# A change to a kernel

A Trainium2 kernel in raw Bass for eight cores. Each change is traced through the code before it is run; then its result is given, and at the end why.

## The inputs

From the reference program:

~~~python
D_MODEL = 2048
BATCH = 4
SEQ = 2048
DEPTH = 1
DEC_BATCH = 8
DEC_SEQ = 8
PAST_LEN = 16384
PAGE_SIZE = 128
N_HEADS_A = 8
HEAD_DIM = 128
D_ATTN = N_HEADS_A * HEAD_DIM
D_CONV = D_MODEL - D_ATTN
CONV_WIDTH = 31
DILATED_PATTERNS = ((128, 1), (512, 4), (2048, 16))
MAX_WINDOW = max(w for w, _ in DILATED_PATTERNS)
BAND_BLOCK = 128
D_FF = 4 * D_MODEL
D_IN = 3 * D_ATTN + 2 * D_CONV
LN_EPS = 1e-5
DN_ALPHA = (2 * DEPTH) ** 0.25
DN_BETA = (8 * DEPTH) ** -0.25
ATTN_SCALE = HEAD_DIM ** -0.5
kernel_name = 'hymba_dilated_attn_conformer_conv_decode_step'
def setup_inputs(seed: int = 0) -> dict:
    key = jax.random.key(seed)
    ks = jax.random.split(key, 18)
    n_buf = min(MAX_WINDOW, PAST_LEN)
    nrm = lambda k, shape, scale: jax.random.normal(k, shape, jnp.float32) * scale
    return {
        'x_prompt': nrm(ks[0], (BATCH, SEQ, D_MODEL), 1.0),
        'x_sample': nrm(ks[1], (DEC_BATCH, DEC_SEQ, D_MODEL), 1.0),
        'cache_k': nrm(ks[2], (DEPTH, DEC_BATCH, n_buf, N_HEADS_A, HEAD_DIM), 1.0),
        'cache_v': nrm(ks[3], (DEPTH, DEC_BATCH, n_buf, N_HEADS_A, HEAD_DIM), 1.0),
        'state_conv': nrm(ks[4], (DEPTH, DEC_BATCH, CONV_WIDTH - 1, D_CONV), 0.5),
        'w_in': nrm(ks[5], (DEPTH, D_MODEL, D_IN), D_MODEL ** -0.5),
        'w_dw': nrm(ks[6], (DEPTH, CONV_WIDTH, D_CONV), CONV_WIDTH ** -0.5),
        'b_dw': nrm(ks[7], (DEPTH, D_CONV), 0.02),
        'ln_conv_g': 1.0 + nrm(ks[8], (DEPTH, D_CONV), 0.02),
        'ln_conv_b': nrm(ks[9], (DEPTH, D_CONV), 0.02),
        'w_out': nrm(ks[10], (DEPTH, D_ATTN + D_CONV, D_MODEL), (D_ATTN + D_CONV) ** -0.5 * DN_BETA),
        'ln1_g': 1.0 + nrm(ks[11], (DEPTH, D_MODEL), 0.02),
        'ln1_b': nrm(ks[12], (DEPTH, D_MODEL), 0.02),
        'w_up': nrm(ks[13], (DEPTH, D_MODEL, D_FF), D_MODEL ** -0.5),
        'w_down': nrm(ks[14], (DEPTH, D_FF, D_MODEL), D_FF ** -0.5 * DN_BETA),
        'ln2_g': 1.0 + nrm(ks[15], (DEPTH, D_MODEL), 0.02),
        'ln2_b': nrm(ks[16], (DEPTH, D_MODEL), 0.02),
    }
~~~

## The kernel

This version passes the check below. Parts that the changes do not touch are left out, as marked.

~~~python
import numpy as np
import concourse.bass as bass
import concourse.mybir as mybir
from concourse.bass_utils import run_bass_kernel_spmd
F32 = mybir.dt.float32
BF16 = mybir.dt.bfloat16
AF = mybir.ActivationFunctionType
ALU = mybir.AluOpType
D = 2048
NP = 1024
NS = 8
NT = NP + NS
# ... lines 13 to 16 left out
SCALE = float(128.0 ** -0.5)
NX = 1064
CE = 1062
KG, GG, AG, VG, QG = 8, 32, 24, 16, 0
XT3 = [(0, 352), (352, 352), (704, 360)]
# ... lines 22 to 30 stand in the diff
KV_OF = [3, 2, 0, 1, 4, 3, 2, 0]
WO_SLOT = [8, 9, 12, 13, 3, 2, 0, 1, 10, 11, 6, 7, 4, 5, 14, 15]
class Marks:
    def __init__(self, nc, known):
        self.nc, self.known = nc, known
# ... lines 36 to 40 left out
    def up(self, name, *event, by=1):
        self.count[name] = self.count.get(name, 0) + by
        self.table[(name,) + event] = self.count[name]
        return self.sem(name), by
    def up16(self, name, *event):
        return self.up(name, *event, by=16)
    def at(self, name, *event):
        return 1 if self.known is None else self.known[(name,) + event]
# ... lines 49 to 51 left out
    def wait_ge(self, name, *event):
        value = self.marks.at(name, *event)
        if self.seen.get(name, 0) < value:
            self.seen[name] = value
            self.h.wait_ge(self.marks.sem(name), value)
# ... lines 57 to 67 left out
def att_order():
# ... lines 69 to 73 left out
    for n in range(len(items) + 3):
# ... lines 75 to 97 left out
        if n in wo_at:
            steps.append(("wo", wo, n))
            wo += 1
        while later and later[0][0] <= n:
            steps.append(later.pop(0)[1])
    return steps + [x[1] for x in later]
HALF = 516
# ... lines 105 to 112 stand in the diff
TEMPS = ("C21", "C22", "C11", "C12")
def weight_order():
    order = [("up0", 0, p) for p in range(4)] + [("U", 1, 0)] + [("D", 0, i) for i in range(4)]
    for b in range(1, 7):
# ... lines 117 to 137 left out
def back_order():
    steps, todo = [], []
# ... lines 140 to 144 left out
    def drain(n):
        for _ in range(min(n, len(todo))):
            steps.append(todo.pop(0))
# ... lines 148 to 150 left out
    for st in range(20):
        for t, dc in ((1, st), (2, st - 4)):
            if 0 <= dc < 16:
                steps.append(("out", t, dc))
                xr_load()
                if t == 2 and dc in (1, 3, 5, 13):
                    steps.append(("wp", (1, 3, 5, 13).index(dc)))
        if st == 0:
            steps.append(("stat", 0))
            todo += norm_order(0)
        elif st == 17:
            drain(99)
# ... lines 163 to 169 stand in the diff
            p, fc = i // 2, i // 2 + 4 * (i % 2)
            steps.append(("up0", fc, t))
            if t == 0:
                if i == 1:
                    drain(99)
                    steps.append(("stat", 2))
                    todo += norm_order(2)
                drain(4)
                if i == 7:
                    drain(99)
# ... lines 180 to 220 left out
    def norm_step(n_norm, n_out):
        drain(n_norm)
# ... lines 223 to 273 left out
        for ti in range(3):
# ... lines 275 to 298 left out
def _build(nc, M):
    def din(name, shape):
        return nc.dram_tensor(name, list(shape), F32, kind="ExternalInput").ap()
# ... lines 302 to 304 left out
    xoA_d = din("xoA", [128, 16, XA])
    xoB_d = din("xoB", [128, 16, NX - XA])
    xc_d = din("xc", [128, 16, NP])
    winP_d = din("winP", [40, 128, 2048])
    winF_d = din("winF", [128, 4 * 2048])
    woutP_d = din("woutP", [16, 128, 2048])
# ... lines 311 to 318 stand in the diff
    ckT_d = din("ckT", [1024, 2048])
    ck_d = din("ck", [2048, 1024])
    cv_d = din("cv", [2048, 1024])
    cvP_d = din("cvP", [8, 128, 2048])
    scT_d = din("scT", [1024, 30])
    sc_d = din("sc", [30, 1024])
# ... lines 325 to 341 left out
    def at(name, off, shape, dt):
        return nc.alloc_sbuf_tensor_at(name, list(shape), dt, offset=off).ap()
    XC = region(33280)
# ... lines 345 to 347 left out
    CV = region(36256)
    SL = region(24576)
    TMP = region(11392)
# ... lines 351 to 353 left out
    def small(name, shape, dt, nbytes):
        t = at(name, so[0], shape, dt)
        so[0] += (nbytes + 31) // 32 * 32
        return t
    ident_b = small("ident_b", [128, 128], BF16, 256)
    ones_f = small("ones_f", [128, 128], F32, 512)
    ones_b = small("ones_b", [128, 128], BF16, 256)
    pch = small("pch_s", [128, 8, 34], F32, 1088)
    u32 = small("u32", [128, 8, 38], F32, 1216)
    KsT = small("KsT", [128, 8, 8], BF16, 128)
# ... lines 364 to 370 stand in the diff
    lnA = small("lnA", [128, 2, 16], F32, 128)
    eps_c = small("eps_c", [128, 1], F32, 4)
    assert so[0] <= SM + 7744, so[0] - SM
    psum = nc.alloc_psum_tensor("psum", [128, 8 * 512], F32).ap()
    banks = [psum[:, i * 512:(i + 1) * 512] for i in range(8)]
    slots = at("slots", SL, [128, 6, 16, 128], BF16)
    xo = at("xo_s", XO, [128, 16, NX], BF16)
    xc = at("xc_s", XC, [128, 16, NP], BF16)
    u_ext = at("u_ext", CV + 18784, [128, 8, 1092], BF16)
    cacc = at("cacc", CV, [128, 8, CE], F32)
    sig = [at("sig%d" % i, TMP + i * 1440, [128, 360], F32) for i in range(4)]
# ... lines 382 to 395 stand in the diff
    v16 = [at("v16_%d" % i, CV + i * 8192, [128, 16, 256], BF16) for i in range(2)]
    EP = [at("EP%d" % i, TMP + i * 1024, [128, 512], BF16) for i in range(6)]
    R_ = at("R_", TMP + 6144, [128, 512], F32)
    qc = [at("qc%d" % i, TMP + 8192 + i * 1024, [128, 512], BF16) for i in range(2)]
    ao_s = at("ao_s", TMP + 10240, [8, 512], BF16)
# ... lines 401 to 421 left out
    FB = front_banks()
# ... lines 423 to 426 left out
    S_BANK = {}
    for kind, *key in ATT:
        if kind in ("S", "sS", "sO", "sT"):
            S_BANK[(kind, key[0])] = len(S_BANK) % 4
# ... lines 431 to 438 stand in the diff
        return slots[:, sl, :, :]
    def pool_front(pool):
        def w_load(k):
            sl = WSLOT[k]
# ... lines 443 to 445 left out
            pool.h.dma_start(out=w_view(sl), in_=winP_d[WSEQ[k]].rearrange("p (c n) -> p c n", c=16)) \
                .then_inc(*M.up16("w%d" % sl, k))
        for g, (c0, c1) in enumerate(FIRST):
            src = winF_d[:, c0 * 512:c1 * 512].rearrange("p (k n) -> p k n", k=4)
            pool.h.dma_start(out=slots[:, 0:4, c0:c1, :].rearrange("p k c n -> p k (c n)"), in_=src) \
                .then_inc(*M.up16("first%d" % g, "w"))
            pool.h.dma_start(out=xo[:, c0:c1, 0:XA], in_=xoA_d[:, c0:c1, :]).then_inc(*M.up16("first%d" % g, "x"))
        for i in range(4):
            pool.h.dma_start(out=xo[:, 4 * i:4 * i + 4, XA:NX], in_=xoB_d[:, 4 * i:4 * i + 4, :]) \
                .then_inc(*M.up16("second%d" % i, 0))
        for k in range(4, 6):
            w_load(k)
        pool.h.dma_start(out=u_ext[:, :, 1054:1084], in_=scT_d.rearrange("(c p) j -> p c j", p=128)) \
# ... lines 459 to 465 stand in the diff
            if ch in (2, 3):
                hf = ch - 2
                pool.h.dma_start(out=xc[:, 8 * hf:8 * hf + 8, :], in_=xc_d[:, 8 * hf:8 * hf + 8, :]) \
                    .then_inc(*M.up16("xc%d" % hf, 0))
# ... lines 470 to 474 left out
        for h in range(4):
            w_load(36 + h)
            if h == 1:
# ... lines 478 to 480 left out
                pool.h.dma_start(out=masks, in_=mask_d).then_inc(*M.up16("mask", 0))
    def sample_load(pool, h):
# ... lines 483 to 488 left out
        pool.h.dma_start(out=kc[i], in_=ckT_d[h * 128:(h + 1) * 128, :]).then_inc(*M.up16("kv%d" % i, h, 0))
        pool.h.dma_start(out=vc[i][:, :, 0:128], in_=cvP_d[h].rearrange("p (t d) -> p t d", t=16)) \
            .then_inc(*M.up16("kv%d" % i, h))
    def pool_att(pool):
        for h in range(4):
            sample_load(pool, h)
        for kind, *key in ATT:
# ... lines 496 to 500 left out
            elif kind == "wo":
                k, n = key
                pool.wait_ge("em", n)
                if k == 0:
                    pool.wait_ge("silu", 2, 7)
# ... lines 506 to 513 left out
                pool.h.dma_start(out=wo[WO_SLOT[k]], in_=woutP_d[k]).then_inc(*M.up16("wo%d" % WO_SLOT[k], "wo", k))
        pool.wait_ge("att", "pv", N_OF[(7, 1, 5)])
        pool.wait_ge("em", N_OF[(7, 1, 5)])
        pool.wait_ge("qc", 7, 1)
        for k in range(10, 16):
            pool.h.dma_start(out=wo[WO_SLOT[k]], in_=woutP_d[k]).then_inc(*M.up16("wo%d" % WO_SLOT[k], "wo", k))
    def cache_copies(sp, i):
        for dst, src in ((ks_d, ck_d), (vs_d, cv_d)):
            sp.h.dma_start(out=dst[i * 255:(i + 1) * 255, :], in_=src[8 + i * 255:8 + (i + 1) * 255, :]) \
                .then_inc(*M.up16("copy", "last"))
        if i == 0:
            sp.h.dma_start(out=convs_d[0:22, :], in_=sc_d[8:30, :]).then_inc(*M.up16("copy", "last"))
    def sp_front(sp):
        sp.h.dma_start(out=pch, in_=pch_d).then_inc(*M.up16("pch", 0))
        sp.h.dma_start(out=lnT, in_=lnT_d).then_inc(*M.up16("lnT", 0))
        sp.wait_ge("u", 7, 2)
        sp.h.dma_start(out=convT_d, in_=u32).then_inc(*M.up16("convT", "last"))
        for h in range(8):
            for t, (t0, n) in enumerate(T3):
                ki = (3 * h + t) % 4
                sp.wait_ge("kc", h, t, 1)
                sp.h.dma_start(out=koutT_d[h * 128:(h + 1) * 128, t0:t0 + n], in_=kst[ki][:, :n]) \
                    .then_inc(*M.up16("kst%d" % ki, 3 * h + t))
# ... lines 537 to 540 left out
        for hp in range(4):
            for tt in range(8, 17):
# ... lines 543 to 549 left out
                sp.h.dma_start(out=od, in_=vst[vi][:rows, :]).then_inc(*M.up16("vst%d" % vi, 9 * hp + tt - 8))
                if tt == 15:
                    sp.h.dma_start(out=vscr_v[:, :, hp * 256:hp * 256 + 256], in_=VN[:, :, hp * 256:hp * 256 + 256]) \
                        .then_inc(*M.up16("vscr%d" % hp, 0))
        for vi in range(4):
            M.up("vst%d" % vi, "last", by=0)
    def v16_load(sp, hp):
        sp.wait_ge("vscr%d" % hp, 0)
        if hp < 2:
            sp.wait_ge("silu", 2, 7)
        else:
            sp.wait_ge("att", "pv", N_OF[(2 * hp - 3, 1, 5)])
        sp.h.dma_start(out=v16[hp % 2], in_=vscr_g[:, :, hp * 256:hp * 256 + 256]).then_inc(*M.up16("v16_%d" % (hp % 2), hp))
    def xr_load(sp, k):
# ... lines 564 to 566 left out
        t0, n = LT[t]
        sp.h.dma_start(out=xr[k % 5][:, :n], in_=xTP_d[dc][:, t0:t0 + n]).then_inc(*M.up16("xr%d" % (k % 5), k))
# ... lines 569 to 577 left out
    def pe_front(pe):
# ... lines 579 to 582 left out
        def group(out, pairs, event):
            n = len(pairs)
            for i, (l, r) in enumerate(pairs):
                mm = pe.h.matmul(out, l, r, start=(i == 0), stop=(i == n - 1))
            mm.then_inc(*M.up("pj", *event))
        for hf in range(2):
            for c in range(16):
# ... lines 590 to 593 left out
                for ch in range(2):
                    for x in "ga":
                        for ti in (2 * hf, 2 * hf + 1):
# ... lines 597 to 600 left out
                            mm = pe.h.matmul(ps(b, n), slots[:, 2 * ch + (x == "g"), c, :], xo[:, c, t0:t0 + n],
                                             start=(c == 0), stop=(c == 15))
                            if c == 15:
                                mm.then_inc(*M.up("pj", "gl", ch, ti, x))
                                held[b] = ("sg" if x == "g" else "u", ch, ti)
        for ch in range(2, 8):
# ... lines 607 to 630 left out
        for hp in range(4):
# ... lines 632 to 634 left out
            for tt in range(17):
# ... lines 636 to 641 left out
                    xs = [xo[:, c, 32 + (tt - 8) * 128:32 + (tt - 8) * 128 + rows] for c in range(16)]
                group(ps(b, 256, rows).rearrange("p (a n) -> p a n", a=2),
                      [(xs[c], slots[:, s0:s0 + 2, c, :]) for c in range(16)], ("v", hp, tt))
                held[b] = ("vc", hp, tt, 1 if tt >= 8 else 0)
# ... lines 646 to 652 stand in the diff
                held[b] = ("qt", h, ti)
                if (h, ti) == (3, 0):
                    for q, (t0_, n_) in enumerate(CT3):
                        for x, (src, done, freed) in enumerate(((S1, ("s1", 7, q), "cm"), (Q1, ("q1", 7, q), "cv"))):
                            b = FB[("st", q, x)]
# ... lines 658 to 664 left out
    def pe_att(pe, held):
# ... lines 666 to 668 left out
        for kind, *key in ATT:
            if kind == "S":
                n, h, f, b = key
                bi = S_BANK[("S", n)]
                bk = banks[bi]
                take(bi)
                pe.wait_ge("qt", h, 2)
                pe.wait_ge("kc", h, 4, 0)
# ... lines 677 to 691 stand in the diff
                n, h, f, b = key
                ob, db = 4 + f, 6 + f
                e = EP[n % 6]
                pe.wait_ge("em", n)
                if b == 0:
# ... lines 697 to 724 stand in the diff
                bi = S_BANK[("sS", h)]
                take(bi)
                pe.wait_ge("kv%d" % KV_OF[h], h)
                pe.wait_ge("qt", h, 2)
# ... lines 729 to 746 left out
            elif kind == "sT":
# ... lines 748 to 751 left out
                pe.wait_ge("ident", 0)
                trv = banks[bi].bitcast(BF16)
                for hh in range(4):
                    mm = pe.h.transpose(trv[:, hh * 8:(hh + 1) * 8], ao_s[0:8, hh * 128:(hh + 1) * 128], ident_b[0:8, 0:8])
                mm.then_inc(*M.up("att", "sT", h))
                held[bi] = ("oAs", h)
        return held
    def act_front(act):
        csq_of = {}
        def square(ch, q):
# ... lines 762 to 771 left out
            if i >= 2:
                act.wait_ge("q1", *csq_of[i - 2])
            act.h.activation(out=csq[i % 2][:, :n], in_=cacc[:, ch, t0:t0 + n], func=AF.Square) \
                .then_inc(*M.up("sq", ch, q))
# ... lines 776 to 784 stand in the diff
            t0, n = gl_tiles(ch)[ti]
            act.wait_ge("pj", "gl", ch, ti, "g")
            if ch < 2:
                if ti >= 2:
# ... lines 789 to 795 left out
        for h in range(8):
            for t, (t0, n) in enumerate(T3):
                b, ki, nk = FB[("k", h, t)], (3 * h + t) % 4, min(n, NP - t0)
                act.wait_ge("pj", "k", h, t)
                act.h.copy(out=KT[:, h, NP + t0:NP + t0 + nk], in_=ps(b, nk)).then_inc(*M.up("kc", h, t, 0))
# ... lines 801 to 804 left out
                act.h.copy(out=kst[ki][:, :n], in_=ps(b, n)).then_inc(*M.up("kc", h, t, 1))
                if t == 2:
                    act.h.copy(out=KsT[:, h, 0:8], in_=banks[b][:, nk:n]).then_inc(*M.up("kc", h, t, 2))
# ... lines 808 to 814 left out
        act.h.copy(out=u6c, in_=u_ext[:, 6, :]).then_inc(*M.up("u6c", 0))
        for hp in range(4):
            for tt in range(17):
                b, rows, g = FB[("v", hp, tt)], 128 if tt < 16 else 8, hp * 17 + tt
                act.wait_ge("pj", "v", hp, tt)
                if tt < 16:
                    act.h.copy(out=VN[:, tt, hp * 256:hp * 256 + 256], in_=ps(b, 256)).then_inc(*M.up("vc", hp, tt, 0))
                else:
                    act.wait_ge("ms", 3)
                    act.h.copy(out=Vs_new[0:8, 2 * hp:2 * hp + 2, 0:128],
                               in_=ps(b, 256, 8).rearrange("p (a n) -> p a n", a=2)).then_inc(*M.up("vc", hp, tt, 0))
                if tt >= 8:
                    i = 9 * hp + tt - 8
                    if i >= 4:
                        act.wait_ge("vst%d" % (i % 4), i - 4)
                    act.h.copy(out=vst[i % 4][:rows, :], in_=ps(b, 256, rows)).then_inc(*M.up("vc", hp, tt, 1))
                if 21 <= g < 39:
# ... lines 832 to 841 stand in the diff
                if k == 9:
                    for q, (c0, cn) in enumerate(CT3):
                        act.wait_ge("pj", "st", q, 0)
                        act.h.mul(out=S1[:, c0:c0 + cn], in_=ps(FB[("st", q, 0)], cn), mul=1.0 / 1024.0) \
                            .then_inc(*M.up("cm", q))
                    for q, (c0, cn) in enumerate(CT3):
# ... lines 848 to 850 left out
                        act.h.activation(out=v, in_=v, func=AF.Ln, bias=eps_c[:, 0:1]).then_inc(*M.up("cl", q))
                        act.wait_ge("cl", q)
                        act.h.activation(out=v, in_=v, func=AF.Exp, scale=-0.5).then_inc(*M.up("cr", q))
# ... lines 854 to 857 left out
    def act_att(act):
        for kind, *key in ATT:
# ... lines 860 to 868 left out
            elif kind == "norm":
# ... lines 870 to 873 left out
                act.h.activation(out=R_, in_=banks[6 + f], func=AF.Ln).then_inc(*M.up("lnd", h, f))
                act.wait_ge("lnd", h, f)
                act.h.activation(out=R_, in_=R_, func=AF.Exp, scale=-1.0).then_inc(*M.up("rd", h, f))
# ... lines 877 to 892 left out
    def dve_front(dve):
        taps = list(CONV)
        def tap(ch, j):
            o = cacc[:, ch, :]
            i_ = u6c[:, j:j + CE] if ch == 6 else u_ext[:, ch, j:j + CE]
            if j == 0:
                dve.wait_ge("pch", 0)
# ... lines 900 to 909 left out
                dve.h.tensor_scalar(out=o, in0=i_, scalar1=pch[:, ch, 0:1], scalar2=pch[:, ch, 31:32],
                                    op0=ALU.mult, op1=ALU.add).then_inc(*M.up("tap", ch, j))
# ... lines 912 to 919 left out
        def sum_piece(ch, q):
# ... lines 921 to 926 left out
            dve.h.tensor_tensor(out=S1[:, t0:t0 + n], in0=cacc[:, 0, t0:t0 + n] if ch == 1 else S1[:, t0:t0 + n],
                                in1=cacc[:, ch, t0:t0 + n], op=ALU.add).then_inc(*M.up("s1", ch, q))
# ... lines 929 to 941 left out
        dve.h.memset(ones_b, 1.0).then_inc(*M.up("ms", 1))
        dve.h.memset(eps_c, EPS).then_inc(*M.up("ms", 2))
        dve.h.memset(Vs_new[:, :, 128:129], 1.0).then_inc(*M.up("ms", 3))
        for ch, ti in GL:
# ... lines 946 to 971 left out
        for ch in (6, 7):
# ... lines 973 to 977 left out
        for q, (t0, n) in enumerate(CT3):
# ... lines 979 to 989 left out
        for q, (t0, n) in enumerate(CT3):
# ... lines 991 to 999 left out
        for i in (3, 2, 0, 1, 4):
            if i == 3:
                dve.wait_ge("pj", "q", 6, 2)
            elif i == 2:
                dve.wait_ge("silu", 2, 7)
# ... lines 1005 to 1010 left out
    def dve_att(dve):
        for kind, *key in ATT:
            if kind == "S":
                n, h, f, b = key
                if b == 0:
# ... lines 1016 to 1026 stand in the diff
                dve.wait_ge("att", "pv", N_OF[(h, f, 5)])
                dve.wait_ge("rd", h, f)
                dve.h.tensor_tensor(out=oA[f][:, h, 0:512], in0=banks[4 + f], in1=R_, op=ALU.mult) \
                    .then_inc(*M.up("oA", h, f))
            elif kind == "sS":
# ... lines 1032 to 1034 left out
                dve.wait_ge("msam", 0)
# ... lines 1036 to 1038 left out
            elif kind == "sO":
# ... lines 1040 to 1048 left out
                dve.h.tensor_scalar(out=ao_s[0:8, (h % 4) * 128:(h % 4 + 1) * 128], in0=o[0:8, 0:128],
                                    scalar1=rc[h % 4][0:8, 0:1], scalar2=None, op0=ALU.mult).then_inc(*M.up("ao", h))
# ... lines 1051 to 1095 left out
    def pool_back(pool):
# ... lines 1097 to 1102 left out
        for kind, *key in BACK:
# ... lines 1104 to 1111 left out
            elif kind == "wp":
                s, = key
                buf, name = w_buf(s)
                if s < 4:
                    pool.wait_ge("bk", "out", 2, (1, 3, 5, 13)[s])
# ... lines 1117 to 1122 left out
                pool.h.dma_start(out=buf, in_=src.rearrange("p (q n) -> p q n", q=4)).then_inc(*M.up16(name, "w", s))
# ... lines 1124 to 1138 left out
    def sp_back(sp):
        for kind, *key in BACK:
            if kind == "xr":
                xr_load(sp, key[0])
            elif kind == "hsave":
                i, = key
                sp.wait_ge("hT", 2 * i, 15)
                sp.wait_ge("pad", 0)
                sp.h.dma_start(out=hscr_d[i], in_=(cB[0] if i == 0 else oA[1]).rearrange("p c n -> p (c n)")) \
                    .then_inc(*M.up16("hsave%d" % i, 0))
            elif kind == "hload":
                sp.wait_ge("bk", "Ux", 6, 3, "M6")
                for i in range(2):
                    sp.wait_ge("hsave%d" % i, 0)
                    sp.h.dma_start(out=(cB[0] if i == 0 else oA[1]).rearrange("p c n -> p (c n)"), in_=hscr_d[i]) \
                        .then_inc(*M.up16("hload%d" % i, 0))
            elif kind == "copy":
                i, b = key
                sp.wait_ge("bk", "dn", b, 3, 2)
                cache_copies(sp, i)
            elif kind == "y":
# ... lines 1160 to 1162 left out
                sp.h.dma_start(out=yT_d[c * 128:(c + 1) * 128, t0:t0 + n], in_=acc[:, c, t0:t0 + n]) \
                    .then_inc(*M.up16("yout", "last"))
# ... lines 1165 to 1168 left out
        sp.wait_ge("copy", "last")
        sp.wait_ge("yout", "last")
    def pe_back(pe, held):
# ... lines 1172 to 1178 left out
        def wide(bank, terms, event):
            n = len(terms)
            for i, (w, x) in enumerate(terms):
                pe.h.matmul(banks[bank][:, 256:512], w, x[:, 0:256], start=(i == 0), stop=(i == n - 1))
                mm = pe.h.matmul(banks[bank + 1][:, 0:HALF - 256], w, x[:, 256:HALF], start=(i == 0), stop=(i == n - 1))
            mm.then_inc(*M.up("bk", *event))
        def narrow(out, terms):
            n = len(terms)
            for i, (w, x) in enumerate(terms):
                mm = pe.h.matmul(out, w, x, start=(i == 0), stop=(i == n - 1))
# ... lines 1189 to 1202 left out
        for step in BACK:
            kind, key = step[0], step[1:]
            if kind == "out":
# ... lines 1206 to 1211 left out
                pe.wait_ge("silu", 2, 7)
# ... lines 1213 to 1218 left out
                else:
                    narrow(ps(b, n), terms).then_inc(*M.up("bk", *step))
                hold(b, nb, ("acc",) + step)
            elif kind == "up0":
# ... lines 1223 to 1227 left out
                pe.wait_ge("hT", 2 * t, 15)
# ... lines 1229 to 1232 left out
            elif kind == "Ux":
# ... lines 1234 to 1237 left out
                pe.wait_ge("hT", 2, 15)
# ... lines 1239 to 1243 left out
            elif kind == "dn":
# ... lines 1245 to 1253 left out
                for p in range(4):
                    for q in ("C11", "C12", "C21", "C22"):
                        pe.wait_ge("hid", blk, p, q)
                    for f2 in range(2):
                        mm = pe.h.matmul(ps(b, n), w[:, (1, 0, 3, 2)[2 * h2 + f2], j % 2, p, :],
                                         hid[(4 * blk + p) % 5][:, f2, t0:t0 + n], start=(k == 0), stop=(k == 7))
                        k += 1
                mm.then_inc(*M.up("bk", *step))
                hold(b, 1, ("acc",) + step)
            elif kind == "up7":
# ... lines 1264 to 1272 left out
                for f in range(2):
                    x0, x1 = max(n0, f * HALF), min(n0 + n, (f + 1) * HALF)
                    if x0 < x1:
                        mm = narrow(banks[b][:, x0 - n0:x1 - n0],
# ... lines 1277 to 1293 left out
            elif kind == "peS":
# ... lines 1295 to 1299 left out
                mm = pe.h.matmul(ps(6, n), ones2, acc[:, DC7[i], t0:t0 + n], start=(i == 0), stop=(i == 15))
# ... lines 1301 to 1321 left out
    def act_back(act):
        for step in BACK:
# ... lines 1324 to 1348 left out
            elif kind == "hT":
# ... lines 1350 to 1353 left out
                act.h.activation(out=(oA if c < 8 else cB)[f][:, c % 8, t0 - f * HALF:t0 + n - f * HALF],
                                 in_=acc[:, c, t0:t0 + n], func=AF.Identity, scale=lnT[:, 0, c:c + 1], bias=lnT[:, 1, c:c + 1]) \
                    .then_inc(*M.up("hT", t, c))
            elif kind == "up0":
# ... lines 1358 to 1360 left out
                act.wait_ge("bk", *step)
# ... lines 1362 to 1367 left out
            elif kind == "cp":
                b, p, x = key
                act.wait_ge("bk", "Ux", b, p, x)
                act.wait_ge(*temp_before(b, p, COPY[x]))
                act.h.copy(out=temp_of(b, p, COPY[x]), in_=two(BB[("Ux", b, p, x)][0])).then_inc(*M.up("cp", *key))
# ... lines 1373 to 1384 left out
            elif kind == "up7":
# ... lines 1386 to 1388 left out
                act.wait_ge("bk", *step)
# ... lines 1390 to 1406 left out
            elif kind == "y":
# ... lines 1408 to 1411 left out
                act.h.activation(out=a, in_=a, func=AF.Identity, scale=lnT[:, 2, c:c + 1],
                                 bias=lnT[:, 3, c:c + 1]).then_inc(*M.up("y", t, c))
    def dve_back(dve):
# ... lines 1415 to 1424 left out
        dve.h.memset(oA[1][:, :, HALF:ROW], 0.0).then_inc(*M.up("pad", 0))
        for step in BACK:
            kind, key = step[0], step[1:]
            if kind == "out":
# ... lines 1429 to 1432 left out
                dve.wait_ge("bk", *step)
# ... lines 1434 to 1440 left out
            elif kind in ("stat", "statL"):
# ... lines 1442 to 1444 left out
                dve.h.tensor_tensor(out=v[:, :n], in0=S[:, :n], in1=S[:, :n], op=ALU.mult).then_inc(*M.up("ssq", kind, t))
                dve.wait_ge("ssq", kind, t)
                dve.wait_ge("bk", kind, t, 1)
                dve.h.scalar_tensor_tensor(out=v[:, :n], in0=stat_out(kind, t, 1), scalar=1.0 / D, in1=v[:, :n],
                                           op0=ALU.mult, op1=ALU.subtract).then_inc(*M.up("var", kind, t))
# ... lines 1450 to 1464 left out
            elif kind == "hsum":
                x, = key
                dve.wait_ge("hT", 2, 15)
# ... lines 1468 to 1474 left out
                elif x == "TC":
                    dve.wait_ge("bk", "up0", 7, 0)
# ... lines 1477 to 1479 left out
                else:
                    dve.wait_ge("bk", "up0", 7, 1)
# ... lines 1482 to 1493 left out
            elif kind == "uc":
# ... lines 1495 to 1506 left out
                elif x == "k":
                    dve.wait_ge("bk", "Ux", b, p, "M1")
                    dve.wait_ge("ud", b, p, "a")
                    ins = dve.h.tensor_tensor(out=C22, in0=M1, in1=C22, op=ALU.subtract)
                elif x == "g":
                    dve.wait_ge("bk", "Ux", b, p, "M1")
                    dve.wait_ge("ud", b, p, "a")
                    ins = dve.h.tensor_tensor(out=C11, in0=M1, in1=C11, op=ALU.add)
                elif x == "b":
                    dve.wait_ge("bk", "Ux", b, p, "M3")
                    dve.wait_ge("ud", b, p, "g5")
                    ins = dve.h.tensor_tensor(out=C12, in0=M3, in1=C12, op=ALU.add)
                elif x == "k3":
                    dve.wait_ge("bk", "Ux", b, p, "M3")
                    dve.wait_ge("ud", b, p, "k")
                    ins = dve.h.tensor_tensor(out=C22, in0=C22, in1=M3, op=ALU.add)
                elif x == "g7":
                    dve.wait_ge("bk", "Ux", b, p, "M7")
                    dve.wait_ge("ud", b, p, "g5")
                    ins = dve.h.tensor_tensor(out=C11, in0=C11, in1=M7, op=ALU.subtract)
                else:
                    dve.wait_ge("bk", "Ux", b, p, "M6")
# ... lines 1529 to 1531 left out
            elif kind == "dn":
# ... lines 1533 to 1535 left out
                dve.wait_ge("bk", *step)
                if blk == 0:
                    dve.wait_ge("hT", 2, 15)
# ... lines 1539 to 1548 left out
            elif kind == "dn7":
# ... lines 1550 to 1552 left out
                dve.wait_ge("bk", *step)
# ... lines 1554 to 1579 left out
        sp_front(sp)
        sp_att(sp)
        sp_back(sp)
    gpsimd_program()
    tensor_program()
# ... lines 1585 to 1591 stand in the diff
    dn = w_down.reshape(8, 2, 4, 128, 2, 4, 2, 128).transpose(0, 5, 3, 4, 1, 6, 2, 7)
    dn = np.stack([dn[:, :, :, 0, 1], dn[:, :, :, 0, 0], dn[:, :, :, 1, 1], dn[:, :, :, 1, 0]], axis=3)
    return np.ascontiguousarray(up).reshape(32, 128, 4096), np.ascontiguousarray(dn).reshape(32, 128, 4096)
def _mult(delta):
    delta = np.asarray(delta)
    m = ((delta >= 0) & (delta <= 128)).astype(np.float32)
    m += ((delta >= 0) & (delta <= 512) & (delta % 4 == 0)).astype(np.float32)
    m += ((delta >= 0) & (delta <= 2048) & (delta % 16 == 0)).astype(np.float32)
    return m
def _mult14(delta):
    delta = np.asarray(delta)
# ... lines 1603 to 1626 stand in the diff
    q = np.arange(8)[None, :]
    for j in range(16):
        msam[:, j, :] = _mult(2048 + q - (j * 128 + p))
    msam[:, 16, :] = _mult(q - p) * (p < 8)
    return msam.reshape(128, -1)
def kernel(x_prompt, x_sample, cache_k, cache_v, state_conv, w_in, w_dw, b_dw, ln_conv_g, ln_conv_b,
# ... lines 1633 to 1637 left out
    pc = np.concatenate([f(w_dw)[0].T, f(b_dw)[0][:, None], f(ln_conv_g)[0][:, None], f(ln_conv_b)[0][:, None]],
                        axis=1)
    pch = np.ascontiguousarray(pc.reshape(8, 128, 34).transpose(1, 0, 2))
    woutP = np.ascontiguousarray(w_out0.reshape(16, 128, 16, 128).transpose(2, 1, 0, 3)).reshape(16, 128, 2048)
# ... lines 1642 to 1648 stand in the diff
    tile_x = lambda a: np.ascontiguousarray(a.T.reshape(16, 128, -1).transpose(1, 0, 2))
    ident = np.eye(128, dtype=np.float32)
    in_maps = []
    for c in range(8):
        b, half = c // 2, c % 2
# ... lines 1654 to 1656 left out
        xTP = np.ascontiguousarray(xres[ORDER].T.reshape(16, 128, NT))
        ctx = x_prompt[b, 0:NP] if half == 1 else np.zeros((NP, D), np.float32)
        xo = tile_x(np.concatenate([ctx[NP - 32:], xres], axis=0))
        ck = cache_k[0, c].reshape(2048, 1024)
        cv = cache_v[0, c].reshape(2048, 1024)
# ... lines 1662 to 1668 stand in the diff
        ))
    nc = build_program()
    res = run_bass_kernel_spmd(nc, in_maps, core_ids=list(range(8)))
    R = res.results
    y_prompt = np.zeros((4, 2048, D), np.float32)
# ... lines 1674 to 1680 left out
    for c in range(8):
        b, half = c // 2, c % 2
# ... lines 1683 to 1699 left out
~~~

## The check

Each version is built for the chip and then run in the instruction-level simulator with its race detector on. The run must end, and the outputs must be finite and agree with the reference within bounds. A version can fail by a data race, a semaphore race, a deadlock, NaN or inf, wrong values, a read of memory that it has not written, or a refusal by the build. The simulator fills memory that was never written with NaN and refuses most reads of bytes that still belong to an earlier tile.

## Change 1, to the kernel above

~~~diff
--- before.py
+++ after.py
@@ -22,9 +22,13 @@
 XA = 536
 XT4 = [(0, 264), (264, 272), (536, 264), (800, 264)]
 FIRST = [(0, 4), (4, 8), (8, 12), (12, 14), (14, 16)]
-CT3 = [(0, 354), (354, 354), (708, 354)]
+CT3 = [(0, 352), (352, 352), (704, 358)]
+Q3 = [(0, 352), (352, 352), (704, 328)]
 T3 = [(0, 344), (344, 344), (688, 344)]
-SEGS = [[(0, 0, 4)], [(-1, 0, 4)], [(-2, 0, 3), (3, 3, 4)], [(-4, 0, 1), (1, 1, 4)], [(-3, 0, 2), (2, 2, 4)]]
+SEGS = [[(0, 0, 5), (5, 5, 8)], [(-1, 0, 4), (4, 4, 8)], [(-2, 0, 3), (3, 3, 8)],
+        [(-3, 0, 2), (2, 2, 7), (7, 7, 8)], [(-4, 0, 1), (1, 1, 6), (6, 6, 8)]]
+STRIP = [5, 1, 2, 3, 4]
+MW = 13 * 64
 WSEQ = [g + ch for ch in range(8) for g in (AG, GG)] + [KG + h for h in range(8)] + [VG + h for h in range(8)] \
     + [QG + h for h in range(8)]
 WSLOT = [k % 6 for k in range(24)] + [0, 1, 2, 3, 0, 1, 2, 3] * 2
@@ -105,8 +109,6 @@
 ROW = 520
 LT = [(0, 516), (516, 344), (860, 172)]
 TL = [(0, 392), (392, 344), (736, 184), (920, 112)]
-SILU_PIECES = [[(0, 354, 0, 0)], [(354, 512, 0, 354), (512, 708, 1, 0)],
-               [(708, 1024, 1, 196), (1054, 1058, 0, 512), (1058, 1062, 1, 512)]]
 DC7 = [dc for i in range(4) for dc in (2 * i, 2 * i + 1, 2 * i + 8, 2 * i + 9)]
 PRODUCT = {"M2": ("X2", "B11"), "M4": ("A22", "TC"), "M1": ("X1", "TA"), "M5": ("X5", "B22"), "M3": ("A11", "TB"),
            "M7": ("X7", "TE"), "M6": ("X6", "TD")}
@@ -163,7 +165,7 @@
             steps.append(("stat", 1))
             todo += norm_order(1)
         else:
-            drain(2 if todo and todo[0][0] == "hT" else 1)
+            drain(2)
     steps.append(("hsave", 0))
     for t in range(2):
         for i in range(8):
@@ -311,8 +313,7 @@
     wupP_d = din("wupP", [32, 128, 4096])
     wdnP_d = din("wdnP", [32, 128, 4096])
     pch_d = din("pch", [128, 8, 34])
-    mask_d = din("mask", [128, 7, 512])
-    val_d = din("val", [128, 2, 128])
+    mask_d = din("mask", [128, 2 * MW + 512])
     msam_d = din("msam", [128, 17 * 8])
     ident_d = din("ident", [128, 128])
     lnT_d = din("lnT", [128, 4, 16])
@@ -364,7 +365,6 @@
     Vs_new = small("Vs_new", [8, 8, 129], BF16, 2064)
     msam = small("msam_s", [128, 17 * 8], BF16, 272)
     Es = [small("Es%d" % i, [128, 144], BF16, 288) for i in range(2)]
-    val = small("val_s", [128, 2, 128], BF16, 512)
     rc = [small("rc%d" % i, [128, 1], F32, 4) for i in range(4)]
     so[0] = SM + 7200
     lnT = small("lnT_s", [128, 4, 16], F32, 256)
@@ -382,14 +382,15 @@
     kst = [at("kst%d" % i, TMP + i * 1376, [128, 344], F32) for i in range(4)]
     S1 = at("S1", TMP + 5696, [128, CE], F32)
     Q1 = at("Q1", TMP + 1440, [128, CE], F32)
-    csq = [at("csq%d" % i, TMP + i * 9952, [128, 354], F32) for i in range(2)]
+    csq = [at("csq%d" % i, TMP + i * 9952, [128, 358], F32) for i in range(2)]
     KT = at("KT", KTO, [128, 8, 2048], BF16)
     VN = at("VN", VNO, [128, 16, 1024], BF16)
     vst = [at("vst%d" % i, SL + 16384 + i * 1024, [128, 256], F32) for i in range(4)]
     u6c = at("u6c", SL + 20480, [128, 1092], BF16)
-    masks = at("masks", SL + 16448, [128, 7, 512], BF16)
+    masks = at("masks", SL + 16448, [128, 2 * MW + 512], BF16)
     QT = at("QT", XC, [128, 8, NT], BF16)
-    cB = [at("cB%d" % i, XC + 16640 + i * 8320, [128, 8, ROW], BF16) for i in range(2)]
+    cB_both = at("cB", XC + 16640, [128, 2, 8, ROW], BF16)
+    cB = [cB_both[:, f] for f in range(2)]
     kv_off = [XO + 16640, XO + 24896, CV + 25152, SL, SL + 8224]
     kc = [at("kc%d" % i, o, [128, 2048], BF16) for i, o in enumerate(kv_off)]
     vc = [at("vc%d" % i, o + 4096, [128, 16, 129], BF16) for i, o in enumerate(kv_off)]
@@ -431,8 +432,14 @@
     N_OF = {tuple(s[2:]): s[1] for s in ATT if s[0] == "S"}
     def ps(bank, n, p=128):
         return banks[bank][:p, :n]
-    def cls(ap):
-        return ap.rearrange("p (x r) -> p r x", r=16)
+    def cls(ap, r=16):
+        return ap.rearrange("p (x r) -> p r x", r=r)
+    def by_half(ap):
+        return ap.rearrange("p (x f r) -> p x f r", f=2, r=8)
+    def mask_of(b, f):
+        if b == 5:
+            return masks[:, 2 * MW:2 * MW + 512]
+        return masks[:, f * MW + 64 * STRIP[b]:f * MW + 64 * STRIP[b] + 512]
     def sig_of(ch, ti):
         return sig[2 * ch + ti % 2 if ch < 2 else ti]
     def w_view(sl):
@@ -459,7 +466,6 @@
             .then_inc(*M.up16("ust", 0))
         pool.h.dma_start(out=ident_b, in_=ident_d).then_inc(*M.up16("ident", 0))
         pool.h.dma_start(out=msam, in_=msam_d).then_inc(*M.up16("msam", 0))
-        pool.h.dma_start(out=val, in_=val_d).then_inc(*M.up16("val", 0))
         for ch in range(8):
             w_load(6 + 2 * ch)
             w_load(7 + 2 * ch)
@@ -646,7 +652,7 @@
         for h in range(8):
             sl = WSLOT[32 + h]
             pe.wait_ge("w%d" % sl, 32 + h)
-            for ti, (t0, n) in enumerate(T3):
+            for ti, (t0, n) in enumerate(Q3):
                 b = FB[("q", h, ti)]
                 take(b)
                 group(ps(b, n), [(slots[:, sl, c, :], xo[:, c, 32 + t0:32 + t0 + n]) for c in range(16)], ("q", h, ti))
@@ -677,15 +683,15 @@
                 if b < 5:
                     qv = QT[:, h, f * 512:(f + 1) * 512]
                     for rel, i0, i1 in SEGS[b]:
-                        j = 8 + 4 * f + rel
-                        mm = pe.h.matmul(bk[:, i0 * 128:i1 * 128], KT[:, h, j * 128:(j + 1) * 128],
-                                         qv[:, i0 * 128:i1 * 128], start=True, stop=True)
+                        j = 8 + rel
+                        mm = pe.h.matmul(bk[:, i0 * 64:i1 * 64], KT[:, h, j * 128:(j + 1) * 128],
+                                         qv[:, i0 * 64:i1 * 64], start=True, stop=True)
                 else:
                     kv = cls(KT[:, h, :])
                     pe.wait_ge("qc", h, f)
-                    for r in range(16):
-                        mm = pe.h.matmul(bk[:, r * 32:(r + 1) * 32], kv[:, r, :],
-                                         qc[f][:, r * 32:(r + 1) * 32], start=True, stop=True)
+                    for r in range(8):
+                        mm = pe.h.matmul(bk[:, r * 64:(r + 1) * 64], kv[:, 8 * f + r, :],
+                                         qc[f][:, r * 64:(r + 1) * 64], start=True, stop=True)
                 mm.then_inc(*M.up("att", "s", n))
                 held[bi] = ("ep", n)
             elif kind == "PV":
@@ -697,28 +703,23 @@
                     take(ob)
                     take(db)
                     pe.wait_ge("ms", 1)
-                    pe.wait_ge("val", 0)
                     pe.wait_ge("vc", h // 2, 15, 1)
                 if b == 5:
-                    pe.h.matmul(cls(banks[db]), val[:, 1, :], e.rearrange("p (r x) -> p r x", r=16),
+                    pe.h.matmul(cls(banks[db], 8), ones_b, e.rearrange("p (r x) -> p r x", r=8),
                                 start=False, stop=True).then_inc(*M.up("att", "dn", n))
                     pe.wait_ge("v16_%d" % (h // 2 % 2), h // 2)
-                    for r in range(16):
-                        mm = pe.h.matmul(cls(banks[ob])[:, r, :], v16[h // 2 % 2][:, r, h % 2 * 128:(h % 2 + 1) * 128],
-                                         e[:, r * 32:(r + 1) * 32], start=False, stop=(r == 15))
+                    for r in range(8):
+                        mm = pe.h.matmul(cls(banks[ob], 8)[:, r, :],
+                                         v16[h // 2 % 2][:, 8 * f + r, h % 2 * 128:(h % 2 + 1) * 128],
+                                         e[:, r * 64:(r + 1) * 64], start=False, stop=(r == 7))
                     held[ob] = ("oA", h, f)
                     held[db] = ("lnd", h, f)
                 else:
-                    if f == 1 or b == 0:
-                        pe.h.matmul(banks[db], ones_b, e, start=(b == 0), stop=False)
-                    else:
-                        for rel, i0, i1 in SEGS[b]:
-                            pe.h.matmul(banks[db][:, i0 * 128:i1 * 128], val[:, 0, :] if rel < 0 else ones_b,
-                                        e[:, i0 * 128:i1 * 128], start=False, stop=False)
+                    pe.h.matmul(banks[db], ones_b, e, start=(b == 0), stop=False)
                     for rel, i0, i1 in SEGS[b]:
-                        j = 8 + 4 * f + rel
-                        mm = pe.h.matmul(banks[ob][:, i0 * 128:i1 * 128], VN[:, j, h * 128:(h + 1) * 128],
-                                         e[:, i0 * 128:i1 * 128], start=(b == 0), stop=False)
+                        j = 8 + rel
+                        mm = pe.h.matmul(banks[ob][:, i0 * 64:i1 * 64], VN[:, j, h * 128:(h + 1) * 128],
+                                         e[:, i0 * 64:i1 * 64], start=(b == 0 and i0 == 0), stop=False)
                 mm.then_inc(*M.up("att", "pv", n))
             elif kind == "sS":
                 h = key[0]
@@ -776,9 +777,14 @@
         def silu(q, ch):
             t0, n = CT3[q]
             act.wait_ge("cn", q, "m", ch // 4)
-            for a0, a1, f, o0 in SILU_PIECES[q]:
-                act.h.activation(out=cB[f][:, ch, o0:o0 + a1 - a0], in_=cacc[:, ch, a0:a1], func=AF.Silu,
-                                 bias=pch[:, ch, 33:34], scale=pch[:, ch, 32:33]).then_inc(*M.up("silu", q, ch))
+            n = min(n, NP - t0)
+            pieces = [(cB_both[:, :, ch, t0 // 2:(t0 + n) // 2].rearrange("p f (x r) -> p x f r", r=8),
+                       by_half(cacc[:, ch, t0:t0 + n]))]
+            if q == 2:
+                pieces.append((cB_both[:, :, ch, 512:HALF], cacc[:, ch, CE - NS:CE].rearrange("p (f s) -> p f s", f=2)))
+            for o, i_ in pieces:
+                act.h.activation(out=o, in_=i_, func=AF.Silu, bias=pch[:, ch, 33:34], scale=pch[:, ch, 32:33]) \
+                    .then_inc(*M.up("silu", q, ch))
         act.wait_ge("lnT", 0)
         act.h.mul(out=lnA, in_=lnT[:, 0:2, :], mul=ALPHA).then_inc(*M.up("lnA", 0))
         for ch, ti in GL:
@@ -832,10 +838,13 @@
                     square((g - 21) // 3, (g - 21) % 3)
         order = [(q, ch) for q in range(3) for ch in range(8)]
         for h in range(8):
-            for ti, (t0, n) in enumerate(T3):
-                k = 3 * h + ti
+            for ti, (t0, n) in enumerate(Q3):
+                k, b, nk = 3 * h + ti, FB[("q", h, ti)], min(n, NP - t0)
                 act.wait_ge("pj", "q", h, ti)
-                act.h.copy(out=QT[:, h, t0:t0 + n], in_=ps(FB[("q", h, ti)], n)).then_inc(*M.up("qt", h, ti))
+                act.h.copy(out=QT[:, h, 0:NP].rearrange("p (f x r) -> p x f r", f=2, r=8)[:, t0 // 16:(t0 + nk) // 16],
+                           in_=by_half(ps(b, nk))).then_inc(*M.up("qt", h, ti))
+                if nk < n:
+                    act.h.copy(out=QT[:, h, NP:NT], in_=banks[b][:, nk:n]).then_inc(*M.up("qt", h, ti))
                 if k in (6, 7, 8):
                     square(6, k - 6)
                     square(7, k - 6)
@@ -1016,11 +1025,11 @@
                     dve.wait_ge("qt", h, 2)
                     if h:
                         dve.wait_ge("att", "s", N_OF[(h - 1, f, 5)])
-                    dve.h.tensor_copy(out=qc[f].rearrange("p (r x) -> p r x", r=16),
-                                      in_=cls(QT[:, h, f * 512:(f + 1) * 512])).then_inc(*M.up("qc", h, f))
+                    dve.h.tensor_copy(out=qc[f].rearrange("p (r x) -> p r x", r=8),
+                                      in_=cls(QT[:, h, f * 512:(f + 1) * 512], 8)).then_inc(*M.up("qc", h, f))
                 dve.wait_ge("mask", 0)
                 dve.wait_ge("ep", n)
-                dve.h.tensor_tensor(out=EP[n % 6], in0=EP[n % 6], in1=masks[:, b if b < 5 else 5 + f, :], op=ALU.mult) \
+                dve.h.tensor_tensor(out=EP[n % 6], in0=EP[n % 6], in1=mask_of(b, f), op=ALU.mult) \
                     .then_inc(*M.up("em", n))
             elif kind == "norm":
                 h, f = key
@@ -1585,7 +1594,8 @@
     scalar_program()
     vector_program()
     sync_program()
-ORDER = np.concatenate([np.arange(512), NP + np.arange(4), 512 + np.arange(512), NP + 4 + np.arange(4)])
+ORDER = np.concatenate([a for f in range(2) for a in
+                        ((16 * np.arange(64)[:, None] + 8 * f + np.arange(8)).reshape(-1), NP + 4 * f + np.arange(4))])
 def _quadrants(w_up, w_down):
     up = w_up.reshape(2, 8, 128, 8, 2, 4, 128).transpose(3, 5, 2, 4, 0, 1, 6)
     up = np.stack([up[:, :, :, 0, 1], up[:, :, :, 0, 0], up[:, :, :, 1, 1], up[:, :, :, 1, 0]], axis=3)
@@ -1603,24 +1613,18 @@
     m = ((delta >= 0) & (delta <= 128)).astype(np.float32)
     m += ((delta >= 0) & (delta <= 512) & (delta % 4 == 0)).astype(np.float32)
     return m
-def _masks():
+def _masks(half):
     p = np.arange(128)[:, None]
-    c = np.arange(128)[None, :]
-    mask = np.zeros((128, 7, 512), np.float32)
-    for b in range(5):
-        for (rel, i0, i1) in SEGS[b]:
-            for i in range(i0, i1):
-                mask[:, b, i * 128:(i + 1) * 128] = _mult14(128 * (i - rel) + c - p)
-    x = np.arange(512)[None, :] % 32
+    c = np.arange(64)[None, :]
+    mask = np.zeros((128, 2 * MW + 512), np.float32)
     for f in range(2):
-        mask[:, 5 + f, :] = (p <= 64 + 32 * f + x).astype(np.float32)
+        for k in range(13):
+            if k >= 5 or half == 1:
+                mask[:, f * MW + 64 * k:f * MW + 64 * (k + 1)] = \
+                    _mult14(128 * (k % 5) + c // 8 * 16 + 8 * f + c % 8 - p)
+    x = np.arange(512)[None, :] % 64
+    mask[:, 2 * MW:] = (p <= 64 + x) & ((p >= 64) | (half == 1))
     return mask
-def _valid(half):
-    v = np.ones((128, 2, 128), np.float32)
-    if half == 0:
-        v[:, 0, :] = 0.0
-        v[0:64, 1, :] = 0.0
-    return v
 def _msam():
     p = np.arange(128)[:, None]
     msam = np.zeros((128, 17, 8), np.float32)
@@ -1642,7 +1646,6 @@
     wupP, wdnP = _quadrants(w_up0, w_down0)
     lnT = np.ascontiguousarray(np.stack([f(a)[0].reshape(16, 128).T for a in (ln1_g, ln1_b, ln2_g, ln2_b)], axis=1))
     msam = _msam()
-    mask = _masks()
     winP = np.ascontiguousarray(w_in0.reshape(16, 128, 40, 128).transpose(2, 1, 0, 3)).reshape(40, 128, 2048)
     first = winP[WSEQ[:4]].reshape(4, 128, 16, 128).transpose(1, 0, 2, 3)
     winF = np.ascontiguousarray(np.concatenate([first[:, :, c0:c1].reshape(128, -1) for c0, c1 in FIRST], axis=1))
@@ -1662,7 +1665,7 @@
         in_maps.append(dict(
             xTP=xTP, xc=tile_x(ctx), xoA=np.ascontiguousarray(xo[:, :, :XA]), xoB=np.ascontiguousarray(xo[:, :, XA:]),
             winP=winP, winF=winF, woutP=woutP, wupP=wupP, wdnP=wdnP, pch=pch, lnT=lnT,
-            mask=mask, val=_valid(half), msam=msam, ident=ident,
+            mask=_masks(half), msam=msam, ident=ident,
             ckT=np.ascontiguousarray(ck.T), ck=ck, cv=cv,
             cvP=np.ascontiguousarray(cv.reshape(16, 128, 8, 128).transpose(2, 1, 0, 3)).reshape(8, 128, 2048),
             scT=np.ascontiguousarray(state_conv[0, c].T), sc=state_conv[0, c],
~~~

### Trace

1. Hunks in order.
 - `CT3`, `Q3`, `SEGS`, `STRIP`, `MW`: conv pieces, query tiles, key/query segments, mask strips.
 - `SILU_PIECES` is removed. `drain(2)` replaces a conditional drain in `back_order`.
 - The `mask_d` shape changes; `val_d`, `val`, its DMA and its wait go.
 - `csq` grows to 358 columns; `masks` becomes 2-D; `cB_both` is one tensor with two views.
 - `cls`, `by_half` and `mask_of` are helpers.
 - PE: q groups over `Q3`; S and PV matmuls in 64-column units, PV in banks `4+f` and `6+f`.
 - ACT: `silu` and the `QT` copy write permuted columns; semaphores `silu` and `qt`.
 - DVE: `qc` copy and mask multiply.
 - Host: `ORDER` and `_masks(half)`; `_valid` is gone.

2. Tile sums. `CT3`: 352+352+358 = 1062 = `CE`. `Q3`: 352+352+328 = 1032 = `NT`. The last q read ends at `32+704+328` = 1064 = `NX`. Every PSUM group is at most 358 fp32, within one bank.

3. Do the larger `csq` tiles hit S1 or Q1? csq0 is TMP+0..1432 and Q1 starts at 1440. Q1 ends at 1440+4248 = 5688, below S1 at 5696. S1 ends at 9944, below csq1 at 9952. csq1 ends at 11384, within the 11392 of TMP. The waits in `square` are partly left out; the extra 16 bytes meet only buffers the old tile already met (kst1 at 1376, ao_s at 10240). Closed.

4. `QT` permutation. The output view is `"p (f x r) -> p x f r"` with x = 64, sliced `t0//16:(t0+nk)//16`.
 - ti=0: x 0..22, source 352 = 22·2·8.
 - ti=1: x 22..44.
 - ti=2: nk = min(328, 320) = 320, x 44..64; then `QT[:, h, NP:NT]` takes the last 8 columns.
 All 1032 columns are written. Position t = 16x+8f+r goes to column 512f+8x+r. Each operand has three free dimensions, inside the 4-D layout; ACT reads PSUM and writes bf16 SBUF, which is legal.

5. Does the doubled `qt` increment let a reader pass early? `up` stores the last count under `(h, ti)`, so `pe.wait_ge("qt", h, 2)` and `held[b] = ("qt", h, ti)` name the count after the second copy. ACT is strict FIFO and increments fire on completion. The same holds for `silu`, now one increment for q=0 and q=1 and two for q=2; `("silu", 2, 7)` is the final count. Closed.

6. `silu` ranges. q=0 writes columns 0..176 of both halves, q=1 176..352, q=2 (n = min(358, 320) = 320) 352..512. The extra piece sends cacc 1054..1062, split (2,4), to columns 512..516. Each piece stays within its own `CT3` range, so the wait `("cn", q, "m", ch // 4)` covers its read.
 cB1 is now written already at q=0. Its bytes, XC+24960..33280, overlap the tail of `xc`, read by the context K and V matmuls. Silu sits in the ACT Q loop, after `act.wait_ge("pj", "q", h, ti)`. PE matmuls complete in program order, so K and V are finished. The row size is 8·520·2 = 8320, so `cB[1]` keeps its old address, and `cB[0]` stays contiguous for `"p c n -> p (c n)"`.

7. Segment coverage, with k = i − rel needed in 0..4 once for each query tile i. Over b=0..4:
 - i=0: 0,1,2,3,4.
 - i=1: 1,2,3,4,0.
 - i=4: 4,0,1,2,3 (b1 uses rel 4).
 - i=5: 0,1,2,3,4 (b0 rel 5, b4 rel 1).
 - i=7: 2,3,4,0,1 (b3 rel 7, b4 rel 6).
 The rest follow the same cycle. Key tile j = 8+rel runs 4..15, inside KT and VN. KT is guarded by `("kc", h, 4, 0)`. VN by `("vc", h // 2, 15, 1)`, which is the last increment of tile 15 and therefore later than tiles 0..14.

8. Mask strips. `STRIP` gives the first block for each b, eight blocks long; block k holds distance k%5.
 - b0 starts at 5: 0,1,2,3,4,0,1,2, matching rel 0 then rel 5.
 - b1 at 1: 1..4, then 0..3.
 - b2 at 2: 2,3,4, then 0..4.
 - b3 at 3: 3,4, then 0..4, then 0.
 - b4 at 4: 4, then 0..4, then 0,1.
 Blocks below 5 are exactly the segments with rel<0 and are zero for half 0. The largest index is 5+8 = 13 = MW/64. The element is `128*(k%5) + c//8*16 + 8*f + c%8 - p`, which is query minus key for the layout of step 4.

9. Removal of `val`. Is invalid context still kept out of the denominator? For half 0 every rel<0 block is zero, and the b=5 mask has `(p >= 64) | (half == 1)`. The masked `e` then enters `ones_b`, so numerator and denominator both drop it. `ones_b` is guarded by `("ms", 1)`. The retained diagonal keeps the sum above zero. No printed line still reads `val`.

10. The b=5 path. `qc[f]` is `[r 8, x 64]` from `cls(..., 8)`; query class is 8f+r. S uses `kv[:, 8*f+r, :]` with 64 columns each, 8·64 = 512. The causal mask is `p <= 64 + x`, correct for one class with 64 context entries. PV uses `v16[...][:, 8*f+r, ...]`, and writes columns r+8x, matching QT order. The last r is 7 and the class index 15.

11. PSUM bits. On `banks[ob]`, b=0 has two segments; only `i0 == 0` has start. Does the second accumulate on stale data? The Trainium skill's PSUM page says a first matmul clears the bits of the whole bank in the written quadrants, and a later one without the flag overwrites where the bit is clear. Columns 320..512 are therefore overwritten, and b=1.. add everywhere. Giving the second segment start would clear the first's bits; `start=(b == 0 and i0 == 0)` avoids that. `banks[db]` starts once over all 512 columns. The S segments each start on disjoint columns and never accumulate, so the cleared bits do not matter.

12. `masks` is 2176·2 = 4352 bytes at SL+16448..20800, smaller than before (to 23616). It starts above the kv buffer end at SL+16448. The load's waits are partly left out, but the span shrank within the old one. Shapes of `mask_d`, the tile and `_masks` agree at [128, 2176]; the cast DMA is on Pool, as the DMA page requires.

13. `ORDER` gives, for each f, 16x+8f+r in (x, r) order, then four samples: the same 516 columns per half as `oA` and `cB`. `xTP` uses it. The output un-permutation is left out; the verdict rests on the printed use.

14. `drain(2)`: all engines walk the one BACK list. Norm items of tile 0 come earlier among `out` steps of tiles 1 and 2. hT of tile 0 rewrites half 0 of oA/cB, while out 1 and 2 read columns 516..1032, half 1 (`LT`). The relative order of norm items is kept, and `drain(99)` still runs at st 17 and in the up0 loop at i=1. `hsave` waits `("hT", 2 * i, 15)`. No cycle appears.

15. Weighing: no fault follows from the printed lines. The riskiest access is the partial-start PV into `banks[ob]`, closed by `start=(b == 0 and i0 == 0)`; next is the strip lookup, closed by step 8. The residue is the left-out users of `ORDER` and the waits around the reordered BACK list. The forecast is a pass.

Verdict before the run: it passes the check (chance of passing: 86 in 100).

### Result

The version passed the check. It also gave the right result on a Trainium2 chip.

## Why change 1 passed

A near version read memory that it had not written, or went out of bounds:

~~~text
RuntimeError: Attempt to read data for sbuf tensor cB0_86 (id: 49) accessed memory that's potentially conflicting with
  - cB_both_88 (line 344, 
~~~

From that version to this one:

~~~diff
--- before.py
+++ after.py
@@ -390,6 +390,6 @@
     masks = at("masks", SL + 16448, [128, 2 * MW + 512], BF16)
     QT = at("QT", XC, [128, 8, NT], BF16)
-    cB = [at("cB%d" % i, XC + 16640 + i * 8320, [128, 8, ROW], BF16) for i in range(2)]
-    cB_both = at("cB_both", XC + 16640, [128, 2, 8, ROW], BF16)
+    cB_both = at("cB", XC + 16640, [128, 2, 8, ROW], BF16)
+    cB = [cB_both[:, f] for f in range(2)]
     kv_off = [XO + 16640, XO + 24896, CV + 25152, SL, SL + 8224]
     kc = [at("kc%d" % i, o, [128, 2048], BF16) for i, o in enumerate(kv_off)]
~~~

The change could most easily have broken at the buffers that `silu` fills. It now writes both halves in one ACT instruction through `cB_both[:, :, ch, ...]`, while other code still uses `cB[f]`, as in `hsave` with `cB[0]`. The version passes because there is one allocation, `at("cB", XC + 16640, [128, 2, 8, ROW], BF16)`, and `cB = [cB_both[:, f] for f in range(2)]` are views of it. Bytes written under one name are then read under the same tensor.

The near version allocated `cB%d` twice at `XC + 16640 + i * 8320` and `cB_both` again over the same bytes. Its message refuses a read of `cB0_86` because it conflicts with `cB_both_88`. The message does not name the reading instruction; likely it is the first back-half read of `cB[0]`. The addresses agree: 8·520·2 = 8320 bytes per half, so `cB_both[:, 1]` starts at XC+24960, as the old `cB1` did.

The rule is the checker's, from the message and the stated check: for most reads, bytes last written as one tensor may not be read as another. The near version's bytes would be the same on a chip, so harm there is unlikely (not run).

The trace in hindsight. Two details are false, and neither changes the verdict. Step 2's "Every PSUM group is at most 358 fp32" holds for the groups over `CT3` and `Q3`, but not for every group: `XT3` has a tile of 360, and the matmul into `banks[db]` writes 512, still one bank. Step 3 names `ao_s` for the extra bytes, but `ao_s` ends at TMP+11264 and csq1's extra bytes are TMP+11368..11384. On the point that decided the near version, step 6 comes nearest, with "`cB[1]` keeps its old address", and step 1 notes "one tensor with two views". Neither asks under which tensor name the bytes are written and read, which decides this case. Step 15 ranks the PV start flag as riskiest instead; step 11's account of it holds.

Step 6 places silu in the ACT Q loop, though the call itself is left out. Steps 3 and 12 leave waits unseen, and step 13 leaves the output un-permutation unseen. The pass settles these for the simulator, and the correct chip result shows right values there.

To carry over. When a change makes one instruction write across buffers that other code reads separately, check that the separate names are views of a single allocation. Equal addresses in two allocations do not satisfy this checker.
